# A change to a kernel

A Trainium2 kernel in Tile. Each change is traced through the code before it is run; then its result is given, and at the end why.

## The inputs

From the reference program:

~~~python
D_MODEL = 1024
BATCH = 1
SEQ = 1024
DEPTH = 1
DEC_BATCH = 8
DEC_SEQ = 4
PAST_LEN = 8192
PAGE_SIZE = 128
D_MIX = D_MODEL
A_HEADS = 4
A_HEAD_DIM = D_MIX // 16
A_WIDTH = A_HEADS * A_HEAD_DIM
A_CHUNK = 128
B_HEADS = 8
B_KEY_DIM = D_MIX // 16
B_VAL_DIM = D_MIX // 16
B_KEY_WIDTH = B_HEADS * B_KEY_DIM
B_WIDTH = B_HEADS * B_VAL_DIM
B_CHUNK = 16
C_WIDTH = D_MIX // 4
C_CONV = 31
D_FF = 4 * D_MODEL
N_IN = 2 * A_WIDTH + 2 * B_KEY_WIDTH + 2 * B_WIDTH + 2 * C_WIDTH
EPS = 1e-6
kernel_name = "hybrid_gmlp_hgrn2_conformer_adaln_step"
_first_inputs = setup_inputs
_narrow_inputs = setup_inputs
~~~

The reference program's inputs, by name, type and shape:

~~~text
x_prompt: float32 [1, 1024, 1024]
x_sample: float32 [8, 4, 1024]
state_hgrn: float32 [1, 8, 8, 64, 64]
state_conv: float32 [1, 8, 30, 256]
c_prompt: float32 [1, 1024]
c_sample: float32 [8, 1024]
w_ada: float32 [1, 1024, 6144]
b_ada: float32 [1, 6144]
g_pre_mix: float32 [1, 1024]
g_post_mix: float32 [1, 1024]
g_pre_mlp: float32 [1, 1024]
g_post_mlp: float32 [1, 1024]
w_in: float32 [1, 1024, 3072]
a_ln_g: float32 [1, 256]
a_ln_b: float32 [1, 256]
a_w_s: float32 [1, 4, 128, 128]
a_b_s: float32 [1, 4, 128]
b_lb: float32 [1, 512]
b_gn_g: float32 [1, 512]
c_w_dw: float32 [1, 31, 256]
c_b_dw: float32 [1, 256]
c_ln_g: float32 [1, 256]
c_ln_b: float32 [1, 256]
w_out: float32 [1, 1024, 1024]
w_up: float32 [1, 1024, 4096]
w_down: float32 [1, 4096, 1024]
~~~

## The kernel

This version passes the check below. Parts that the changes do not touch are left out, as marked.

~~~python
from contextlib import ExitStack
import concourse.bass as bass
import concourse.tile as tile
from concourse import mybir
from concourse._compat import with_exitstack
F32 = mybir.dt.float32
F32R = mybir.dt.float32r
I32 = mybir.dt.int32
AF = mybir.ActivationFunctionType
ALU = mybir.AluOpType
NCH = 3
CW = 352
NT = NCH * CW
NP = 1024
NS = 32
EPS = 1e-6
N_E = 16
T_GROUP = 3.57
V_BADA, V_GPM, V_GOM, V_GPL, V_GOL, V_GN, V_WDW, V_BDW, V_LNG, V_LNB, V_LB = (
    0, 48, 56, 64, 72, 80, 84, 146, 148, 150, 152)
V_N = 156
K_ID, K_ONE, K_BLK, K_MEAN, K_EPS, K_N = 0, 128, 256, 384, 512, 513
M_C64, M_TRIL, M_S4, M_SEQ, M_N = 0, 64, 192, 224, 232
class Metered:
    def __init__(self, eng, price, credit, key):
        self._eng, self._price, self._credit, self._key = eng, price, credit, key
    def __getattr__(self, op):
        f = getattr(self._eng, op)
        def call(**kw):
            out = kw["out"]
            n = 1
            for x in out.shape[1:]:
                n *= x
            self._credit[self._key] -= self._price(op, n, kw)
            return f(**kw)
        return call
def dve_price(op, n, kw):
    if op == "reciprocal":
        return 0.1 + n * 6.25e-3
    if op in ("tensor_scalar", "tensor_copy"):
        return 0.07 + n * 0.55e-3
    return 0.07 + n * 1.04e-3
def act_price(op, n, kw):
    return 0.1 + n * 0.83e-3
def pe_price(op, n, kw):
    if op == "transpose":
        return 0.11
    x = kw["lhsT"]
    if x.dtype == F32R:
        return 0.0
    p, m = x.shape[0], x.shape[1]
    if p == 128 and m > 64:
        return max(0.21, n * 1.68e-3)
    return max(0.03, n * 0.5e-3 if m <= 32 else n * 0.9e-3)
@with_exitstack
def trunk_kernel(ctx: ExitStack, tc: tile.TileContext, xT, cT, wada0, wada, vec, cst, msk, win, wout, wup,
# ... lines 57 to 59 left out
    credit = {"dve": 0.0, "act": 0.0, "pe": 0.0}
    PE = Metered(nc.tensor, pe_price, credit, "pe")
    ACT = Metered(nc.scalar, act_price, credit, "act")
    DVE = Metered(nc.vector, dve_price, credit, "dve")
    POOL, SP = nc.gpsimd, nc.sync
    cp = ctx.enter_context(tc.tile_pool(name="cp", bufs=1))
    wp = ctx.enter_context(tc.tile_pool(name="wp", bufs=2))
    hp = ctx.enter_context(tc.tile_pool(name="hp", bufs=6))
    ep = ctx.enter_context(tc.tile_pool(name="ep", bufs=N_E))
    sp = ctx.enter_context(tc.tile_pool(name="sp", bufs=3))
    pm = ctx.enter_context(tc.tile_pool(name="pm", bufs=3, space=bass.MemoryType.PSUM))
    pb = ctx.enter_context(tc.tile_pool(name="pb", bufs=5, space=bass.MemoryType.PSUM))
    dp = ctx.enter_context(tc.tile_pool(name="dp", bufs=1, space=bass.MemoryType.DRAM))
    mixer = ExitStack()
    mp = mixer.enter_context(tc.tile_pool(name="mp", bufs=1))
    def r(ap):
        return ap.bitcast(F32R)
    def full(name):
        return ep.tile([128, NT], F32, tag="e", name=name)
    held = [0]
    def drop(n=1):
        held[0] -= n
    def room(n=1):
        return held[0] + n <= N_E
    def e(name):
        while not room():
            step(T_GROUP)
        held[0] += 1
        return full(name)
    def e3(name):
        return ep.tile([128, 3, CW], F32, tag="e", name=name)
    def rs(name):
        return sp.tile([128, 512], F32, tag="rs", name=name)
    def bank(name):
        return pb.tile([128, 512], F32, tag="b", name=name)
    queues = {"first": [], "recur": [], "stage": [], "ada": [], "conv": []}
    due = dict.fromkeys(queues, 0.0)
    clock = [0.0]
    def add_task(kind, gen):
        queues[kind].append(gen)
    def step(t):
        clock[0] += t
        for k in ("dve", "act"):
            credit[k] = min(credit[k] + t, t)
        credit["pe"] = min(0.45 * t, 1.7)
        again = True
        while again:
            again = False
            for kind, q in queues.items():
                if q and due[kind] <= clock[0] and min(credit.values()) > 0:
                    try:
                        due[kind] = clock[0] + (next(q[0]) or 0.0)
                    except StopIteration:
                        q.pop(0)
                    again = True
                    break
    def finish():
        while any(queues.values()):
            step(T_GROUP)
    cst_t = cp.tile([128, K_N], F32, name="cst_t")
    SP.dma_start(out=cst_t, in_=cst)
    csT = mp.tile([128, 8, 32], F32, name="csT")
    SP.dma_start(out=csT, in_=cT)
    vec_t = cp.tile([128, V_N], F32, name="vec_t")
    SP.dma_start(out=vec_t, in_=vec)
    msk_t = cp.tile([128, M_N], I32, name="msk_t")
    ident = cst_t[:, K_ID:K_ID + 128]
    ones = cst_t[:, K_ONE:K_ONE + 128]
    blk = cst_t[:, K_BLK:K_BLK + 128]
    mean256 = cst_t[:, K_MEAN:K_MEAN + 128]
    eps = cst_t[:, K_EPS:K_EPS + 1]
    def vc(o, n):
        return vec_t[:, o:o + n]
    jobs = []
    ready = []
# ... lines 135 to 156 left out
    raws = []
    def fetch():
        if jobs:
            src, shape = jobs.pop(0)
            raw = wp.tile(shape, F32, tag="raw", name="raw", bufs=3)
            SP.dma_start(out=raw, in_=src)
            raws.append((raw, shape))
    def split_next():
        if not raws:
            fetch()
        if not raws:
            return
        raw, shape = raws.pop(0)
        n_w[0] += 1
        pool = wpools[n_w[0] % len(wpools)]
        hi = pool.tile(shape, F32, tag="whi", name="whi")
        lo = pool.tile(shape, F32, tag="wlo", name="wlo")
        ACT.copy(out=r(hi), in_=raw)
        DVE.tensor_tensor(out=r(lo), in0=raw, in1=hi, op=ALU.subtract)
        ready.append((hi, lo))
        while jobs and len(raws) < 2:
            fetch()
    def weights():
        while not ready:
            split_next()
        w = ready.pop(0)
        while len(ready) < len(wpools) // 3 + 1 and (raws or jobs):
            split_next()
        return w
    def product(ps, w, xs, nk, first=True, last=True):
        hi, lo = w
        for k in range(nk):
            xh, xl = xs(k)
            a, b = first and k == 0, last and k == nk - 1
            PE.matmul(out=ps, lhsT=r(hi(k)), rhs=r(xh), start=a, stop=False)
            PE.matmul(out=ps, lhsT=r(hi(k)), rhs=r(xl), start=False, stop=False)
            PE.matmul(out=ps, lhsT=r(lo(k)), rhs=r(xh), start=False, stop=b)
    def pm_tile():
        return pm.tile([128, CW], F32, tag="m", name="pmt")
    mod = cp.tile([128, 48, 9], F32, name="mod")
    scT = mp.tile([128, 8, 32], F32, name="scT")
    def add_bada(pt, m, n):
        sp_ = 8 if n == 2 else 4
        DVE.tensor_tensor(
            out=mod[:, m:m + sp_ * n, :].rearrange("p (v i) n -> p v i n", v=n)[:, :, 0:4, :], in0=pt,
            in1=vc(V_BADA + m, sp_ * n).rearrange("p (v i o) -> p v i o", v=n, o=1)[:, :, 0:4, :].to_broadcast(
                [128, n, 4, 9]), op=ALU.add)
    def ada_load(j):
        ts = []
        for kk in range(4):
            raw = ep.tile([128, 2, 512], F32, tag="e", name="rawada")
            SP.dma_start(out=raw, in_=wada0[j, kk])
            ts.append(raw)
        return ts
    def ada_product(raws, sb):
        ps = pb.tile([128, 128], F32, tag="b", name="adaps")
        for kk in range(4):
            for k2 in range(2):
                for g in range(4):
                    PE.matmul(out=ps[32 * g:32 * g + 32, :], lhsT=scT[:, 2 * kk + k2, :],
                              rhs=raws[kk][:, k2, g * 128:g * 128 + 128], start=(kk + k2 == 0),
                              stop=(kk == 3 and k2 == 1), skip_group_check=True)
        ACT.copy(out=sb, in_=ps)
    def ada_turn(sb, half):
        pt = pb.tile([128, 2, 128], F32, tag="b", name="adapt")
        for jj in range(2):
            PE.transpose(out=pt[:, jj, :], in_=sb[:, jj, :], identity=ident)
        add_bada(pt.rearrange("p v (i n) -> p v i n", n=32)[:, :, :, 0:9], 4 * half, 2)
        DVE.scalar_tensor_tensor(out=G1[:, 4 * half:4 * half + 4, :], in0=mod[:, 8 + 4 * half:12 + 4 * half, :],
                                 scalar=1.0, in1=bc9(V_GPM)[:, 4 * half:4 * half + 4, :], op0=ALU.add, op1=ALU.mult)
    def ada(q):
        ps = bank("adaps")
        for k in range(8):
            while not room(4):
                yield 2.0
            raws = [e("rawada") for h2 in range(2)]
            for h2 in range(2):
                SP.dma_start(out=raws[h2][:, 0:1024], in_=wada[q - 1, k, h2])
            yield 7.0
            for j in range(4):
                PE.matmul(out=ps[32 * j:32 * j + 32, :], lhsT=scT[:, k, :],
                          rhs=raws[j // 2][:, (j % 2) * 512:(j % 2) * 512 + 512],
                          start=(k == 0), stop=(k == 7), skip_group_check=True)
            drop(2)
            yield
        while not room(3):
            yield 2.0
        sb = e("adasb")
        ACT.copy(out=sb[:, 0:512], in_=ps)
        yield 3.0
        pt = pb.tile([128, 4, 128], F32, tag="b", name="adapt")
        for i in range(4):
            PE.transpose(out=pt[:, i, :], in_=sb[:, i * 128:(i + 1) * 128], identity=ident)
        add_bada(pt.rearrange("p i (j n) -> p j i n", n=32)[:, :, :, 0:9], 16 * q, 4)
        drop()
        yield
    def bc9(o):
        return vc(o, 8).rearrange("p (k o) -> p k o", o=1).to_broadcast([128, 8, 9])
    def scale_vec(v, o, name):
        t = cp.tile([128, 8, 9], F32, name=name)
        DVE.scalar_tensor_tensor(out=t, in0=mod[:, 8 * v:8 * v + 8, :], scalar=1.0, in1=bc9(o),
                                 op0=ALU.add, op1=ALU.mult)
        return t
    def gate_vec(v, o, name):
        t = cp.tile([128, 8, 9], F32, name=name)
        DVE.tensor_tensor(out=t, in0=mod[:, 8 * v:8 * v + 8, :], in1=bc9(o), op=ALU.mult)
        return t
    KK = ((0, 3), (3, 3), (6, 2))
    def rstd_tile(name):
        return sp.tile([128, CW], F32, tag="rstd", name=name, bufs=2)
    def rstd_from(ps):
        t = rstd_tile("rstd")
        ACT.activation(out=t, in_=ps, func=AF.Sqrt, scale=1.0 / 1024, bias=eps)
        DVE.reciprocal(out=t, in_=t)
        return t
    def sum_squares(src, box):
        sq = hc("sq")
        for kk, (k0, n) in enumerate(KK):
# ... lines 275 to 280 left out
        ps = pb.tile([128, CW], F32, tag="b", name="stps")
        PE.matmul(out=ps, lhsT=ones, rhs=sq[:, 0, :], start=True, stop=True)
        box.append(rstd_from(ps))
        yield
    def seqs(ap):
        n = ap.shape[1]
        return ap[:, :, 1:9].rearrange("p k (b o) -> p k b o", o=1).to_broadcast([128, n, 8, 4])
    def b4(ap):
        return ap.rearrange("p k (b t) -> p k b t", t=4)
    def normed(c, src, rstd, G):
        w = CW if c < 2 else CW - NS
        for kk, (k0, n) in enumerate(KK):
            t = src(kk)
            for i in range(n):
                DVE.scalar_tensor_tensor(out=t[:, i, 0:w], in0=t[:, i, 0:w], scalar=G[:, k0 + i, 0:1],
                                         in1=rstd[:, 0:w], op0=ALU.mult, op1=ALU.mult)
            if c == 2:
                DVE.tensor_tensor(out=t[:, 0:n, w:], in0=t[:, 0:n, w:], in1=rep(rstd[:, w:], n), op=ALU.mult)
                DVE.tensor_tensor(out=b4(t[:, 0:n, w:]), in0=b4(t[:, 0:n, w:]), in1=seqs(G[:, k0:k0 + n, :]),
                                  op=ALU.mult)
            yield kk
    def modulated(c, src, rstd, G, sh, hi, lo):
        w = CW if c < 2 else CW - NS
        for kk in normed(c, src, rstd, G):
# ... lines 305 to 321 left out
            yield
    def rep(ap, n):
        return ap.rearrange("p (o t) -> p o t", o=1).to_broadcast([ap.shape[0], n, ap.shape[1]])
    def hc(name):
        return hp.tile([128, 8, CW], F32, tag="c", name=name)
    def load3(src, name):
        ts = []
        for kk, (k0, n) in enumerate(KK):
            t = e3(f"{name}{kk}")
            SP.dma_start(out=t[:, 0:n, :], in_=src[:, k0:k0 + n, :])
            ts.append(t)
        return lambda kk: ts[kk][:, 0:KK[kk][1], :]
    ACT.activation(out=scT, in_=csT, func=AF.Sigmoid)
    DVE.tensor_tensor(out=scT, in0=scT, in1=csT, op=ALU.mult)
    xs_in = [load3(xT[c], f"x{c}_") for c in range(NCH)]
    for c in range(NCH):
        ps = pb.tile([128, CW], F32, tag="b", name="stps")
        sq = hc("sq")
        for kk, (k0, n) in enumerate(KK):
            ACT.activation(out=sq[:, k0:k0 + n, :], in_=xs_in[c](kk), func=AF.Square)
        for k in range(8):
            PE.matmul(out=ps, lhsT=ones, rhs=sq[:, k, :], start=(k == 0), stop=(k == 7))
        rstd = rstd_from(ps)
        for kk, (k0, n) in enumerate(KK):
            DVE.tensor_tensor(out=xs_in[c](kk), in0=xs_in[c](kk), in1=rep(rstd, n), op=ALU.mult)
    G1 = cp.tile([128, 8, 9], F32, name="G1")
    ada_sb = ep.tile([128, 2, 2, 128], F32, tag="e", name="ada_sb")
    for jj in range(2):
        ada_product(ada_load(2 * jj), ada_sb[:, 0, jj, :])
    w_first = [weights()]
    w_first.append(ready.pop(0))
    ada_raw = ada_load(1)
    SP.dma_start(out=msk_t, in_=msk)
    h = [(hc(f"h{c}hi"), hc(f"h{c}lo")) for c in range(NCH)]
    sh1 = mod[:, 0:8, :]
    def first_h(k, c):
        w = CW if c < 2 else CW - NS
        u = xs_in[c](k // 3)[:, k % 3, :]
        hi, lo = h[c][0][:, k, :], h[c][1][:, k, :]
        if k % 2:
            ACT.activation(out=u[:, 0:w], in_=u[:, 0:w], func=AF.Identity, scale=G1[:, k, 0:1], bias=sh1[:, k, 0:1])
        else:
            DVE.tensor_scalar(out=u[:, 0:w], in0=u[:, 0:w], scalar1=G1[:, k, 0:1], scalar2=sh1[:, k, 0:1],
                              op0=ALU.mult, op1=ALU.add)
        if c == 2:
            us = u[:, w:].rearrange("p (b t) -> p b t", t=4)
            for v, op in ((G1, ALU.mult), (sh1, ALU.add)):
                DVE.tensor_tensor(out=us, in0=us, in1=v[:, k, 1:9].rearrange("p (b o) -> p b o", o=1).to_broadcast(
                    [128, 8, 4]), op=op)
        ACT.copy(out=r(hi), in_=u)
        DVE.tensor_tensor(out=r(lo), in0=u, in1=hi, op=ALU.subtract)
    def first_blocks(evacs):
        pss = [[pm_tile() for c in range(NCH)], [pb.tile([128, CW], F32, tag="b", name="pmt2") for c in range(NCH)]]
        raw = ada_raw
        for k in range(8):
            if k % 4 == 0:
                ada_turn(ada_sb[:, k // 4], k // 4)
            if k in (2, 3):
                ada_product(raw, ada_sb[:, 1, k - 2, :])
                raw = ada_load(3) if k == 2 else None
            for c in range(NCH):
                first_h(k, c)
                for m in range(2):
                    hi, lo = w_first[m]
                    product(pss[m][c], (lambda i: hi[:, k, :], lambda i: lo[:, k, :]),
                            lambda i: (h[c][0][:, k, :], h[c][1][:, k, :]), 1, k == 0, k == 7)
        for m in range(2):
            for c in range(NCH):
                evacs[m](c, pss[m][c])
                step(T_GROUP / 3)
    wT = mp.tile([128, 4, 128], F32, name="wT")
    wTs = mp.tile([32, 4, 32], F32, name="wTs")
    aw_t = ep.tile([128, 4, 128], F32, tag="e", name="aw_t")
    aws_t = mp.tile([32, 4, 32], F32, name="aws_t")
    SP.dma_start(out=aw_t, in_=aw)
    SP.dma_start(out=aws_t, in_=aws)
    POOL.memset(wT, 0.0)
    POOL.memset(wTs, 0.0)
    DVE.copy_predicated(out=wT, mask=rep(msk_t[:, M_TRIL:M_TRIL + 128], 4), data=aw_t)
    DVE.copy_predicated(out=wTs, mask=rep(msk_t[0:32, M_TRIL:M_TRIL + 32], 4), data=aws_t)
    lbw = cp.tile([128, 4, 4], F32, name="lbw")
    lb, omlb, lse, lsr = (lbw[:, i, :] for i in range(4))
    DVE.tensor_tensor(out=lse, in0=vc(V_LB, 4), in1=vc(V_LB, 4), op=ALU.subtract)
    ACT.activation(out=lse, in_=lse, func=AF.Exp)
    DVE.reciprocal(out=lsr, in_=lse)
    DVE.tensor_tensor(out=lse, in0=lse, in1=lsr, op=ALU.mult)
    DVE.tensor_tensor(out=lb, in0=lse, in1=lse, op=ALU.subtract)
    DVE.tensor_scalar(out=omlb, in0=lb, scalar1=-1.0, scalar2=1.0, op0=ALU.mult, op1=ALU.add)
    def in_block(evac):
        hi, lo = weights()
        for c in range(NCH):
            ps = pm_tile()
            product(ps, (lambda k: hi[:, k, :], lambda k: lo[:, k, :]),
                    lambda k: (h[c][0][:, k, :], h[c][1][:, k, :]), 8)
            evac(c, ps)
            step(T_GROUP)
    def ch(t, c):
        return t[:, c * CW:(c + 1) * CW]
    ys = [None] * 8
    cvx = []
    cvq = []
    cva = [None, None]
    cvhist = mp.tile([128, 2, 8, 34], F32, name="cvhist")
    SP.dma_start(out=cvhist[:, :, :, 0:30], in_=sconv)
# ... lines 426 to 431 left out
        SP.dma_start(out=cvp[:, j, :], in_=x[:, 1024:1054])
# ... lines 433 to 452 left out
    def conv_blocks(j):
        sg, x = e(f"cvsg{j}"), e(f"cvx{j}")
        POOL.memset(x[:, 0:30], 0.0)
        cvx.append(x)
        def ev_gate(c, ps):
            ACT.activation(out=ch(sg, c), in_=ps, func=AF.Sigmoid)
        def ev_a(c, ps):
            w = CW if c < 2 else CW - NS
            DVE.tensor_tensor(out=x[:, 30 + c * CW:30 + c * CW + w], in0=ps[:, 0:w],
                              in1=sg[:, c * CW:c * CW + w], op=ALU.mult)
            if c == 2:
                DVE.tensor_tensor(out=cvhist[:, j, :, 30:34], in0=ps[:, w:].rearrange("p (b t) -> p b t", t=4),
                                  in1=sg[:, NP:].rearrange("p (b t) -> p b t", t=4), op=ALU.mult)
        if j:
            in_block(ev_gate)
            in_block(ev_a)
            SP.dma_start(out=cvs, in_=cvhist[:, :, :, 4:34])
        else:
            first_blocks((ev_gate, ev_a))
        drop()
        add_task("conv", conv_taps(j))
    def conv_tail():
        while not room(3):
            yield 2.0
        sq = [e(f"y{6 + j}") for j in range(2)]
        yield 4.0
        for c in range(NCH):
            mu = pb.tile([128, CW], F32, tag="b", name="cmu")
# ... lines 481 to 487 left out
        for c in range(NCH):
            vv = pb.tile([128, CW], F32, tag="b", name="cvv")
# ... lines 490 to 507 left out
    d1 = mp.tile([128, NT], F32, name="d1")
    POOL.memset(d1, 0.0)
    at_s = mp.tile([64, 32], F32, name="at_s")
    POOL.memset(at_s, 0.0)
    vx = mp.tile([64, 8, 64], F32, name="vx")
    POOL.memset(vx, 0.0)
    hg_o = mp.tile([128, 4, 64], F32, name="hg_o")
    def starts(t):
        return (t[:, 0:NP].rearrange("p (a i) -> p a i", i=16)[:, :, 0:1],
                t[:, NP:].rearrange("p (a i) -> p a i", i=4)[:, :, 0:1])
    kq_free = [0]
    qq_free = [0]
    def pair_blocks(p):
        st = {"f": e("f")}
        sts.append(st)
        def ev_f(c, ps):
            ACT.activation(out=ch(st["f"], c), in_=ps, func=AF.Sigmoid)
        in_block(ev_f)
        add_task("stage", stage(p, st))
        q = e("q")
        def ev_q(c, ps):
            sg = rs("sgq")[:, 0:CW]
            ACT.activation(out=sg, in_=ps, func=AF.Sigmoid)
            DVE.scalar_tensor_tensor(out=ch(q, c), in0=ps, scalar=0.125, in1=sg, op0=ALU.mult, op1=ALU.mult)
        in_block(ev_q)
        st["q"] = q
        vf = e("vf")
        def ev_i(c, ps):
            ACT.copy(out=ch(vf, c), in_=ps)
        in_block(ev_i)
        st["vf"] = vf
        add_task("recur", recur(p, st))
    def gate_block(p):
        gq = e("gq")
        def ev_g(c, ps):
            sg = rs("sgg")[:, 0:CW]
            ACT.activation(out=sg, in_=ps, func=AF.Sigmoid)
            DVE.tensor_tensor(out=ch(gq, c), in0=ps, in1=sg, op=ALU.mult)
        in_block(ev_g)
        sts[p]["g"] = gq
    sts = []
    def stage(p, st):
        TT = DVE.tensor_tensor
# ... lines 551 to 554 left out
        kq = e("k")
# ... lines 556 to 560 left out
        P = f
        DVE.tensor_tensor_scan(out=P, data0=f, data1=d1, initial=0.0, op0=ALU.mult, op1=ALU.add)
# ... lines 563 to 568 left out
        dec = mp.tile([128, 80], F32, tag="dec", name="dec", bufs=2)
        T16 = P[:, 0:NP].rearrange("p (a s i) -> p a s i", s=2, i=16)[:, :, :, 15]
        D32, D64, rTa = dec[:, 0:32], dec[:, 32:48], dec[:, 48:80]
        DVE.reciprocal(out=rTa, in_=T16[:, :, 0])
# ... lines 573 to 575 left out
        def bc(ap, n):
            return ap.rearrange("p a (s o) -> p a s o", o=1).to_broadcast([128, 16, 2, n])
        def bc1(ap, n):
            return ap.rearrange("p (a o) -> p a o", o=1).to_broadcast([128, ap.shape[1], n])
        AB = lambda t, half: t[:, :, 0::2, 16 * half:16 * half + 16]
# ... lines 581 to 588 left out
        KQ = mp.tile([128, 1536], F32, tag="kq", name="KQ")
        K64 = KQ[:, 0:NP].rearrange("p (a s i) -> p a s i", s=2, i=32)
        KA = KQ[:, NP:].rearrange("p (a i) -> p a i", i=32)
# ... lines 592 to 597 left out
        kps = mp.tile([128, NS], F32, tag="kps", name="kps", bufs=2)
        TT(out=kps.rearrange("p (b t) -> p b t", t=4), in0=kq[:, NP:].rearrange("p (b t) -> p b t", t=4),
           in1=bc1(Ts, 4), op=ALU.mult)
        Tsc = mp.tile([128, 8], F32, tag="Tsc", name="Tsc", bufs=2)
        DVE.tensor_copy(out=Tsc, in_=Ts)
        st.update(kq=kq, KQ=KQ, kps=kps, Tsc=Tsc, dec=dec)
# ... lines 604 to 607 left out
        QQ = mp.tile([128, 16, 3, 32], F32, tag="qq", name="QQ")
# ... lines 609 to 621 left out
    def by_head(out, ps, i):
        for hh in range(2):
            for x in range(2):
                ACT.copy(out=out[64 * hh:64 * hh + 64, 8 * i + x:8 * i + 8:2, :],
                         in_=ps[64 * x:64 * x + 64, :, 64 * hh:64 * hh + 64])
    def sample_by_head(out, src):
        ps = pb.tile([32, 128], F32, tag="b", name="shps")
        PE.transpose(out=ps, in_=src, identity=ident)
        for hh in range(2):
            ACT.copy(out=out[32 * hh:32 * hh + 32, :], in_=ps[:, 64 * hh:64 * hh + 64])
    def expand(vs):
        DVE.copy_predicated(
            out=vx, mask=msk_t[0:64, M_SEQ:M_SEQ + 8].rearrange("p (b o) -> p b o", o=1).to_broadcast([64, 8, 64]),
            data=vs.rearrange("p (o v) -> p o v", o=1).to_broadcast([64, 8, 64]))
    def recur(p, st):
        s0t = mp.tile([128, 8, 64], F32, tag="s0", name="s0t")
        SP.dma_start(out=s0t, in_=s0[:, p])
        vf = st.pop("vf")
        vt = vf[:, 0:NP].rearrange("p (b v) -> p b v", v=64)
        for i in range(2):
            ps = pb.tile([128, 4, 128], F32, tag="b", name="vtps")
# ... lines 643 to 647 left out
        vs = mp.tile([64, 64], F32, tag="vs", name="vs", bufs=2)
# ... lines 649 to 653 left out
        KQ, k2, dec, kps, Tsc = st["KQ"], st["kq"], st["dec"], st["kps"], st["Tsc"]
        D64 = dec[:, 32:48]
        kt = KQ[:, 0:NP].rearrange("p (b v) -> p b v", v=64)
        for i in range(2):
            ps = pb.tile([128, 4, 128], F32, tag="b", name="ktps")
# ... lines 659 to 663 left out
        ks = mp.tile([64, 64], F32, tag="ks", name="ks", bufs=2)
# ... lines 665 to 670 left out
        sc = [pb.tile([128, 8, 64], F32, tag="b", name=f"sc{i}") for i in range(2)]
# ... lines 672 to 682 left out
        scs = pb.tile([64, 32], F32, tag="b", name="scs")
# ... lines 684 to 692 left out
        DVE.copy_predicated(out=at_s, mask=msk_t[0:64, M_S4:M_S4 + 32], data=scs)
        yield
        us = [pb.tile([128, 8, 64], F32, tag="b", name=f"us{i}") for i in range(2)]
# ... lines 696 to 703 left out
        S = q2[:, 0:NP].rearrange("p (b v) -> p b v", v=64)
# ... lines 705 to 713 left out
        ob = [pb.tile([128, 8, 64], F32, tag="b", name=f"ob{i}") for i in range(2)]
# ... lines 715 to 731 left out
        oo, sq = k2, vf
# ... lines 733 to 740 left out
        uss = pb.tile([128, 8, 64], F32, tag="b", name="uss")
# ... lines 742 to 744 left out
        os_ = pb.tile([128, NS], F32, tag="b", name="os_")
# ... lines 746 to 757 left out
        DVE.tensor_tensor(out=s0t, in0=s0t, in1=uss, op=ALU.add)
# ... lines 759 to 762 left out
        for c in range(NCH):
            ps = pb.tile([128, CW], F32, tag="b", name="gnps")
# ... lines 765 to 778 left out
    def gmlp():
        vt = []
        vts = mp.tile([32, 256], F32, name="gvts")
        rows = e("rows")[:, 0:768].rearrange("p (a v) -> p a v", v=128)
        SP.dma_start(out=rows, in_=arows)
        lnb_t = rows[:, 0:4, :].rearrange("p (a j) v -> p a (j v)", a=2)
        absb_t = rows[:, 4:6, :]
        mv = mp.tile([128, 9, 2], F32, name="gmv")
        bst = mp.tile([128, 9, 6], F32, name="gbst")
# ... lines 788 to 790 left out
            def ev_v(c, ps):
                ACT.activation(out=ch(vf, c), in_=ps, func=AF.Gelu)
            in_block(ev_v)
            vfs.append(vf)
        def by_token():
# ... lines 796 to 798 left out
            for g0 in range(0, 8, 2):
                ps = pb.tile([128, 2, 256], F32, tag="b", name="gvps")
# ... lines 801 to 810 left out
            ps = pb.tile([32, 256], F32, tag="b", name="gvsps")
# ... lines 812 to 837 left out
        us = []
        def mix(j):
            if True:
                y = us[j]
                ys[j] = y
                for i in range(2):
                    ps = pb.tile([128, 4, 128], F32, tag="b", name="gmps")
                    for g in range(4):
                        for hh in range(2):
                            PE.matmul(out=ps[64 * hh:64 * hh + 64, g, :],
                                      lhsT=vt[i][:, g, 128 * j + 64 * hh:128 * j + 64 * hh + 64],
                                      rhs=wT[:, 2 * j + hh, :], start=True, stop=True, skip_group_check=True)
                    yv = y[:, 512 * i:512 * i + 512]
                    t = rs("gmt").rearrange("p (g t) -> p g t", t=128)
                    DVE.tensor_tensor(out=t, in0=ps, in1=rep(absb_t[:, j, :], 4), op=ALU.add)
                    DVE.tensor_tensor(out=yv, in0=yv, in1=t.rearrange("p g t -> p (g t)"), op=ALU.mult)
                    yield
                ps = pb.tile([128, NS], F32, tag="b", name="gmsp")
                for hh in range(2):
                    PE.matmul(out=ps[64 * hh:64 * hh + 64, :],
                              lhsT=vts[:, 128 * j + 64 * hh:128 * j + 64 * hh + 64],
                              rhs=wTs[:, 2 * j + hh, :], start=True, stop=True, skip_group_check=True)
                yv = y[:, NP:]
                t = mp.tile([128, 8, 4], F32, tag="gmts", name="gmts")
                DVE.tensor_tensor(out=t, in0=ps.rearrange("p (b t) -> p b t", t=4),
                                  in1=rep(absb_t[:, j, 0:4], 8), op=ALU.add)
                DVE.tensor_tensor(out=yv, in0=yv, in1=t.rearrange("p b t -> p (b t)"), op=ALU.mult)
                drop(3 * j)
                yield
        for j in range(2):
            u = e(f"gu{j}")
            def ev_u(c, ps):
                ACT.activation(out=ch(u, c), in_=ps, func=AF.Gelu)
            in_block(ev_u)
            us.append(u)
            add_task("first", mix(j))
    conv_blocks(0)
    add_task("ada", ada(1))
    add_task("ada", ada(2))
    for p in range(4):
        pair_blocks(p)
        if p == 0:
            conv_blocks(1)
        gate_block(p)
    gmlp()
    finish()
    mixer.close()
    e2 = ctx.enter_context(tc.tile_pool(name="e2", bufs=5))
    w2 = ctx.enter_context(tc.tile_pool(name="w2", bufs=1))
# ... lines 887 to 891 left out
    x1d = dp.tile([NCH, 128, 8, CW], F32, name="x1d")
    h2 = [None] * NCH
    ysp = [None] * NCH
    def split_y(c):
        hi, lo = hc(f"yh{c}"), hc(f"yl{c}")
        for k in (6, 7, 2, 3, 4, 0, 1, 5):
            y = ch(ys[k], c)
            ACT.copy(out=r(hi[:, k, :]), in_=y)
            DVE.tensor_tensor(out=r(lo[:, k, :]), in0=y, in1=hi[:, k, :], op=ALU.subtract)
            yield
        ysp[c] = lambda k: (hi[:, k, :], lo[:, k, :])
    def blocks_of(ts):
        return lambda kk: ts[kk][:, 0:KK[kk][1], :], lambda m: ts[m // 3][:, m % 3, :]
    def extra(name):
        return e2.tile([128, 3, CW], F32, tag="e2", name=name)
    def after_mix(c, src):
        box = []
        for d in sum_squares(src, box):
            yield d
        for kk in normed(c, src, box.pop(), Go1):
            k0, n = KK[kk]
            xr = extra("xr")
            SP.dma_start(out=xr[:, 0:n, :], in_=xT[c][:, k0:k0 + n, :])
            yield 3.0
            DVE.tensor_tensor(out=src(kk), in0=src(kk), in1=xr[:, 0:n, :], op=ALU.add)
            POOL.dma_start(out=x1d[c, :, k0:k0 + n, :], in_=src(kk))
            yield
        for d in sum_squares(src, box):
            yield d
        hi, lo = hc(f"h2{c}hi"), hc(f"h2{c}lo")
        for d in modulated(c, src, box.pop(), G2, sh2, hi, lo):
            yield d
        h2[c] = (hi, lo)
    add_task("first", split_y(0))
    finish()
    for c in range(NCH):
        src, o = blocks_of([(e3 if c < 2 else extra)(f"o{c}") for kk in KK])
        while ysp[c] is None:
            step(T_GROUP)
        for m in range(8):
            hi, lo = weights()
            ps = pm_tile()
            product(ps, (lambda k: hi[:, k, :], lambda k: lo[:, k, :]), ysp[c], 8)
            ACT.copy(out=o(m), in_=ps)
            step(T_GROUP)
            if m == 4 and c < 2:
                add_task("first", split_y(c + 1))
        add_task("recur", after_mix(c, src))
    acc = [None] * NCH
    def up_group(w, a, c):
        hi, lo = w
        ps = pm_tile()
        product(ps, (lambda k: hi[:, k, :], lambda k: lo[:, k, :]),
                lambda k: (h2[c][0][:, k, :], h2[c][1][:, k, :]), 8)
        ah, al = a
        t = rs("relu")[:, 0:CW]
        ACT.activation(out=t, in_=ps, func=AF.Relu)
        s2 = rs("rsq")[:, 0:CW]
        DVE.tensor_tensor(out=s2, in0=t, in1=t, op=ALU.mult)
        ACT.activation(out=r(ch(ah, c)), in_=t, func=AF.Square)
        DVE.tensor_tensor(out=r(ch(al, c)), in0=s2, in1=ch(ah, c), op=ALU.subtract)
        step(T_GROUP)
    def down_group(w, mm, m, acts, c, j):
        hi, lo = w
        ps = pm_tile()
        product(ps, (lambda k: hi[:, mm, k, :], lambda k: lo[:, mm, k, :]),
                lambda k: (ch(acts[k][0], c), ch(acts[k][1], c)), 4)
        a = acc[c][1](m)
        if j == 0:
            ACT.copy(out=a, in_=ps)
        else:
            DVE.tensor_tensor(out=a, in0=a, in1=ps, op=ALU.add)
        step(T_GROUP / 2)
    def after_ff(c):
        src = acc[c][0]
        x1 = hc("x1")
        SP.dma_start(out=x1, in_=x1d[c])
        box = []
        for d in sum_squares(src, box):
            yield d
        for kk in normed(c, src, box.pop(), Go2):
            k0, n = KK[kk]
            DVE.tensor_tensor(out=src(kk), in0=src(kk), in1=x1[:, k0:k0 + n, :], op=ALU.add)
            SP.dma_start(out=yT[c, :, k0:k0 + n, :], in_=src(kk))
            yield
    for j in range(8):
        acts = [(full("ah"), full("al")) for f in range(4)]
        if j == 0:
            for cs in ((0, 1), (2,)):
                for c in cs:
                    while h2[c] is None:
                        step(T_GROUP)
                    for f in range(4):
                        up_group(weights(), acts[f], c)
                if cs[0] == 0:
                    for c in range(NCH):
                        acc[c] = blocks_of([(extra if (c, kk) == (2, 2) else e3)("acc") for kk in range(3)])
                for m2 in range(4):
# ... lines 990 to 1015 left out
_OUTS = [
# ... lines 1017 to 1019 left out
def _pack(f):
    import numpy as np
    def by_feature(v):
        return np.asarray(v).reshape(-1, 128).T
    def blocks(w):
        k, m = w.shape
        return w.reshape(k // 128, 128, m // 128, 128).transpose(2, 1, 0, 3)
# ... lines 1027 to 1032 left out
    c[1:9] = f["c_sample"]
    a["cT"] = c.reshape(32, 8, 128).transpose(2, 1, 0)
    wa = f["w_ada"][0]
    a["wada0"] = wa[:, 0:2048].reshape(4, 2, 128, 4, 512).transpose(3, 0, 2, 1, 4)
    a["wada"] = wa[:, 2048:].reshape(8, 128, 2, 2, 1024).transpose(2, 0, 3, 1, 4)
    a["vec"] = np.concatenate([
        by_feature(f["b_ada"][0]), by_feature(f["g_pre_mix"][0]), by_feature(f["g_post_mix"][0]),
# ... lines 1040 to 1053 left out
    msk = z((128, M_N), np.int32)
# ... lines 1055 to 1073 left out
    aws = z((8, 4, 4, 8, 4), np.float32)
# ... lines 1075 to 1078 left out
    bias = f["a_b_s"][0].reshape(2, 2, 128).transpose(1, 0, 2)
    a["arows"] = np.concatenate([np.broadcast_to(rows, (128, 4, 128)), np.repeat(bias, 64, axis=0)], axis=1)
    return {k: np.ascontiguousarray(v) for k, v in a.items()}
def _unpack(o):
    import numpy as np
    y = o["yT"].transpose(0, 3, 2, 1).reshape(NT, 1024)
    return (
        np.ascontiguousarray(y[0:NP]).reshape(1, NP, 1024),
        np.ascontiguousarray(y[NP:]).reshape(8, 4, 1024),
        np.ascontiguousarray(o["hgp"].reshape(2, 64, 4, 64).transpose(2, 0, 1, 3)).reshape(1, 1, 8, 64, 64),
        np.ascontiguousarray(o["hgs"].reshape(2, 64, 4, 8, 64).transpose(3, 2, 0, 1, 4)).reshape(1, 8, 8, 64, 64),
        np.ascontiguousarray(o["cvp"].transpose(2, 1, 0)).reshape(1, 1, 30, 256),
        np.ascontiguousarray(o["cvs"].transpose(2, 3, 1, 0)).reshape(1, 8, 30, 256),
        np.ascontiguousarray(o["gvs"]).reshape(1, 8, 4, 256),
    )
def kernel(**inputs):
# ... lines 1095 to 1100 left out
    for name, a in arrays.items():
        aps[name] = nc.dram_tensor(f"in_{name}", a.shape, mybir.dt.from_np(a.dtype), kind="ExternalInput").ap()
    for name, shape in _OUTS:
        aps[name] = nc.dram_tensor(f"out_{name}", shape, F32, kind="ExternalOutput").ap()
# ... lines 1105 to 1109 left out
~~~

## The check

Each version is built for the chip and then run in the instruction-level simulator with its race detector on. The run must end, and the outputs must be finite and agree with the reference within bounds. A version can fail by a data race, a semaphore race, a deadlock, NaN or inf, wrong values, a read of memory that it has not written, or a refusal by the build. The simulator fills memory that was never written with NaN and refuses most reads of bytes that still belong to an earlier tile. Tile gives a tile its slot at its first write; tiles of one tag take their slots in the order in which the code first writes them, while other ready work may be reordered; a deadlock over slots is found when the kernel is built. The race detector takes semaphore waits and drains, with what follows from them, as order. Queue order serves between TensorE's matmuls and transposes, except in the row-tile case below; on another engine it does not order a compute instruction's write after an earlier compute instruction's read, whatever the distance. It also counts as data races, when nothing orders them, two engines on one PSUM bank and 32-partition quadrant, reads included; two matmuls from different row tiles of one tiling mode into one bank and quadrant; and two Pool instructions in which different Q7 cores both read or both write the same 16 partitions, the cores being counted from each operand's start partition. A wait on an engine's compute instruction covers its earlier compute instructions. Most reads of SBUF or PSUM bytes last written under another tensor's name are refused, padding included.

## Change 1, to the kernel above

~~~diff
--- before.py
+++ after.py
@@ -83,7 +83,7 @@
         return held[0] + n <= N_E
     def e(name):
         while not room():
-            step(T_GROUP)
+            step(T_GROUP / 2)
         held[0] += 1
         return full(name)
     def e3(name):
@@ -93,20 +93,31 @@
     def bank(name):
         return pb.tile([128, 512], F32, tag="b", name=name)
     queues = {"first": [], "recur": [], "stage": [], "ada": [], "conv": []}
+    uses = {"conv": ("dve",), "ada": ("pe",)}
     due = dict.fromkeys(queues, 0.0)
-    clock = [0.0]
+    clock = [0.0, 0.0]
     def add_task(kind, gen):
-        queues[kind].append(gen)
+        def w(g, n=gen.__name__):
+            print(f"{clock[0]:8.1f} start {n}", held[0])
+            t0 = clock[0]
+            ws = 0
+            for d in g:
+                if d: ws += 1
+                yield d
+            print(f"{clock[0]:8.1f} end {n} took {clock[0]-t0:.1f} waits {ws}", held[0])
+        print(f"{clock[0]:8.1f} add {gen.__name__}", {k: len(v) for k, v in queues.items()})
+        queues[kind].append(w(gen))
     def step(t):
+        t += max(0.0, clock[1] - credit["pe"])
         clock[0] += t
         for k in ("dve", "act"):
-            credit[k] = min(credit[k] + t, t)
-        credit["pe"] = min(0.45 * t, 1.7)
+            credit[k] = min(credit[k] + t, t + 1.0)
+        credit["pe"] = clock[1] = min(credit["pe"] + 0.5 * t, 1.0)
         again = True
         while again:
             again = False
             for kind, q in queues.items():
-                if q and due[kind] <= clock[0] and min(credit.values()) > 0:
+                if q and due[kind] <= clock[0] and all(credit[k] > 0 for k in uses.get(kind, credit)):
                     try:
                         due[kind] = clock[0] + (next(q[0]) or 0.0)
                     except StopIteration:
@@ -114,8 +125,9 @@
                     again = True
                     break
     def finish():
+        print(f"{clock[0]:8.1f} finish", {k: len(v) for k, v in queues.items()})
         while any(queues.values()):
-            step(T_GROUP)
+            step(T_GROUP / 2)
     cst_t = cp.tile([128, K_N], F32, name="cst_t")
     SP.dma_start(out=cst_t, in_=cst)
     csT = mp.tile([128, 8, 32], F32, name="csT")
@@ -191,39 +203,49 @@
             PE.matmul(out=ps, lhsT=r(hi(k)), rhs=r(xh), start=a, stop=False)
             PE.matmul(out=ps, lhsT=r(hi(k)), rhs=r(xl), start=False, stop=False)
             PE.matmul(out=ps, lhsT=r(lo(k)), rhs=r(xh), start=False, stop=b)
+    def product8(ps, w, xs):
+        hi, lo = w
+        product(ps, (lambda k: hi[:, k, :], lambda k: lo[:, k, :]), xs, 4, True, False)
+        step(T_GROUP / 2)
+        product(ps, (lambda k: hi[:, k + 4, :], lambda k: lo[:, k + 4, :]), lambda k: xs(k + 4), 4, False, True)
     def pm_tile():
         return pm.tile([128, CW], F32, tag="m", name="pmt")
     mod = cp.tile([128, 48, 9], F32, name="mod")
     scT = mp.tile([128, 8, 32], F32, name="scT")
-    def add_bada(pt, m, n):
-        sp_ = 8 if n == 2 else 4
-        DVE.tensor_tensor(
-            out=mod[:, m:m + sp_ * n, :].rearrange("p (v i) n -> p v i n", v=n)[:, :, 0:4, :], in0=pt,
-            in1=vc(V_BADA + m, sp_ * n).rearrange("p (v i o) -> p v i o", v=n, o=1)[:, :, 0:4, :].to_broadcast(
-                [128, n, 4, 9]), op=ALU.add)
-    def ada_load(j):
-        ts = []
-        for kk in range(4):
-            raw = ep.tile([128, 2, 512], F32, tag="e", name="rawada")
-            SP.dma_start(out=raw, in_=wada0[j, kk])
-            ts.append(raw)
-        return ts
-    def ada_product(raws, sb):
+    def add_bada(pt, m, n, nb, apart):
+        at = lambda t: t.rearrange("p (v i) n -> p v i n", v=n)[:, :, 0:nb, :]
+        e_ = m + apart * n
+        DVE.tensor_tensor(out=at(mod[:, m:e_, :]), in0=pt,
+                          in1=at(vc(V_BADA + m, e_ - m).rearrange("p (k o) -> p k o", o=1)).to_broadcast(
+                              [128, n, nb, 9]), op=ALU.add)
+    def ada_load(s):
+        at = []
+        if s % 2 == 0:
+            ts = [(full("rawada")[:, 0:1024].rearrange("p (k n) -> p k n", n=512), 2) for i in range(4)]
+        else:
+            ts = [(mp.tile([128, 3, 512], F32, tag=tag, name="rawada"), 3) for tag in ("kq", "qq")]
+            ts.append((full("rawada")[:, 0:1024].rearrange("p (k n) -> p k n", n=512), 2))
+        k0 = 0
+        for t, n in ts:
+            SP.dma_start(out=t, in_=wada0[s, :, k0:k0 + n, :])
+            at += [t[:, i, :] for i in range(n)]
+            k0 += n
+        return at
+    def ada_first(raws):
         ps = pb.tile([128, 128], F32, tag="b", name="adaps")
-        for kk in range(4):
-            for k2 in range(2):
-                for g in range(4):
-                    PE.matmul(out=ps[32 * g:32 * g + 32, :], lhsT=scT[:, 2 * kk + k2, :],
-                              rhs=raws[kk][:, k2, g * 128:g * 128 + 128], start=(kk + k2 == 0),
-                              stop=(kk == 3 and k2 == 1), skip_group_check=True)
+        for k in range(8):
+            for g in range(4):
+                PE.matmul(out=ps[32 * g:32 * g + 32, :], lhsT=scT[:, k, :], rhs=raws[k][:, g * 128:g * 128 + 128],
+                          start=(k == 0), stop=(k == 7), skip_group_check=True)
+        return ps
+    def ada_turn(ps, s):
+        sb = mp.tile([128, 128], F32, tag="adasb", name="adasb")
         ACT.copy(out=sb, in_=ps)
-    def ada_turn(sb, half):
-        pt = pb.tile([128, 2, 128], F32, tag="b", name="adapt")
-        for jj in range(2):
-            PE.transpose(out=pt[:, jj, :], in_=sb[:, jj, :], identity=ident)
-        add_bada(pt.rearrange("p v (i n) -> p v i n", n=32)[:, :, :, 0:9], 4 * half, 2)
-        DVE.scalar_tensor_tensor(out=G1[:, 4 * half:4 * half + 4, :], in0=mod[:, 8 + 4 * half:12 + 4 * half, :],
-                                 scalar=1.0, in1=bc9(V_GPM)[:, 4 * half:4 * half + 4, :], op0=ALU.add, op1=ALU.mult)
+        pt = pb.tile([128, 2, 2, 32], F32, tag="b", name="adapt")
+        PE.transpose(out=pt.rearrange("p v i n -> p (v i n)"), in_=sb, identity=ident)
+        add_bada(pt[:, :, :, 0:9], 2 * s, 2, 2, 8)
+        DVE.scalar_tensor_tensor(out=G1[:, 2 * s:2 * s + 2, :], in0=mod[:, 8 + 2 * s:10 + 2 * s, :],
+                                 scalar=1.0, in1=bc9(V_GPM)[:, 2 * s:2 * s + 2, :], op0=ALU.add, op1=ALU.mult)
     def ada(q):
         ps = bank("adaps")
         for k in range(8):
@@ -247,7 +269,7 @@
         pt = pb.tile([128, 4, 128], F32, tag="b", name="adapt")
         for i in range(4):
             PE.transpose(out=pt[:, i, :], in_=sb[:, i * 128:(i + 1) * 128], identity=ident)
-        add_bada(pt.rearrange("p i (j n) -> p j i n", n=32)[:, :, :, 0:9], 16 * q, 4)
+        add_bada(pt.rearrange("p i (j n) -> p j i n", n=32)[:, :, :, 0:9], 16 * q, 4, 4, 4)
         drop()
         yield
     def bc9(o):
@@ -334,87 +356,107 @@
     ACT.activation(out=scT, in_=csT, func=AF.Sigmoid)
     DVE.tensor_tensor(out=scT, in0=scT, in1=csT, op=ALU.mult)
     xs_in = [load3(xT[c], f"x{c}_") for c in range(NCH)]
+    x_s = mp.tile([128, 8, NS], F32, tag="s0", name="x_s")
+    SP.dma_start(out=x_s, in_=xT[2, :, :, CW - NS:])
+    ada_raw = ada_load(0)
+    fetch()
+    fetch()
+    ada_next = ada_load(1)
+    SP.dma_start(out=msk_t, in_=msk)
+    sqs = [hc(f"sq{c}") for c in range(NCH)]
     for c in range(NCH):
-        ps = pb.tile([128, CW], F32, tag="b", name="stps")
-        sq = hc("sq")
         for kk, (k0, n) in enumerate(KK):
-            ACT.activation(out=sq[:, k0:k0 + n, :], in_=xs_in[c](kk), func=AF.Square)
+            ACT.activation(out=sqs[c][:, k0:k0 + n, :], in_=xs_in[c](kk), func=AF.Square)
+    pss = [pb.tile([128, CW], F32, tag="b", name="stps") for c in range(NCH)]
+    for c in range(NCH):
         for k in range(8):
-            PE.matmul(out=ps, lhsT=ones, rhs=sq[:, k, :], start=(k == 0), stop=(k == 7))
-        rstd = rstd_from(ps)
-        for kk, (k0, n) in enumerate(KK):
-            DVE.tensor_tensor(out=xs_in[c](kk), in0=xs_in[c](kk), in1=rep(rstd, n), op=ALU.mult)
+            PE.matmul(out=pss[c], lhsT=ones, rhs=sqs[c][:, k, :], start=(k == 0), stop=(k == 7))
+    rstds = [sp.tile([128, 512], F32, tag="rs", name="rstd")[:, 0:CW] for c in range(NCH)]
+    for c in range(NCH):
+        ACT.activation(out=rstds[c], in_=pss[c], func=AF.Sqrt, scale=1.0 / 1024, bias=eps)
+    for c in range(NCH):
+        DVE.reciprocal(out=rstds[c], in_=rstds[c])
+    DVE.tensor_tensor(out=x_s, in0=x_s, in1=rep(rstds[2][:, CW - NS:], 8), op=ALU.mult)
     G1 = cp.tile([128, 8, 9], F32, name="G1")
-    ada_sb = ep.tile([128, 2, 2, 128], F32, tag="e", name="ada_sb")
-    for jj in range(2):
-        ada_product(ada_load(2 * jj), ada_sb[:, 0, jj, :])
-    w_first = [weights()]
-    w_first.append(ready.pop(0))
-    ada_raw = ada_load(1)
-    SP.dma_start(out=msk_t, in_=msk)
+    split_next()
+    split_next()
+    w_first = [ready.pop(0) for m in range(2)]
     h = [(hc(f"h{c}hi"), hc(f"h{c}lo")) for c in range(NCH)]
     sh1 = mod[:, 0:8, :]
     def first_h(k, c):
         w = CW if c < 2 else CW - NS
-        u = xs_in[c](k // 3)[:, k % 3, :]
-        hi, lo = h[c][0][:, k, :], h[c][1][:, k, :]
-        if k % 2:
-            ACT.activation(out=u[:, 0:w], in_=u[:, 0:w], func=AF.Identity, scale=G1[:, k, 0:1], bias=sh1[:, k, 0:1])
-        else:
-            DVE.tensor_scalar(out=u[:, 0:w], in0=u[:, 0:w], scalar1=G1[:, k, 0:1], scalar2=sh1[:, k, 0:1],
-                              op0=ALU.mult, op1=ALU.add)
-        if c == 2:
-            us = u[:, w:].rearrange("p (b t) -> p b t", t=4)
-            for v, op in ((G1, ALU.mult), (sh1, ALU.add)):
-                DVE.tensor_tensor(out=us, in0=us, in1=v[:, k, 1:9].rearrange("p (b o) -> p b o", o=1).to_broadcast(
-                    [128, 8, 4]), op=op)
+        u = xs_in[c](k // 3)[:, k % 3, 0:w]
+        hi, lo = h[c][0][:, k, 0:w], h[c][1][:, k, 0:w]
+        DVE.scalar_tensor_tensor(out=u, in0=u, scalar=G1[:, k, 0:1], in1=rstds[c][:, 0:w], op0=ALU.mult, op1=ALU.mult)
+        ACT.activation(out=r(hi), in_=u, func=AF.Identity, bias=sh1[:, k, 0:1], scale=1.0)
+        DVE.scalar_tensor_tensor(out=r(lo), in0=u, scalar=sh1[:, k, 0:1], in1=hi, op0=ALU.add, op1=ALU.subtract)
+    def first_h_sample(k, n):
+        u = x_s[:, k:k + n, :]
+        hi, lo = h[2][0][:, k:k + n, CW - NS:], h[2][1][:, k:k + n, CW - NS:]
+        DVE.tensor_tensor(out=b4(u), in0=b4(u), in1=seqs(G1[:, k:k + n, :]), op=ALU.mult)
+        DVE.tensor_tensor(out=b4(u), in0=b4(u), in1=seqs(sh1[:, k:k + n, :]), op=ALU.add)
         ACT.copy(out=r(hi), in_=u)
         DVE.tensor_tensor(out=r(lo), in0=u, in1=hi, op=ALU.subtract)
     def first_blocks(evacs):
         pss = [[pm_tile() for c in range(NCH)], [pb.tile([128, CW], F32, tag="b", name="pmt2") for c in range(NCH)]]
-        raw = ada_raw
-        for k in range(8):
-            if k % 4 == 0:
-                ada_turn(ada_sb[:, k // 4], k // 4)
-            if k in (2, 3):
-                ada_product(raw, ada_sb[:, 1, k - 2, :])
-                raw = ada_load(3) if k == 2 else None
+        def products(k):
             for c in range(NCH):
-                first_h(k, c)
                 for m in range(2):
                     hi, lo = w_first[m]
                     product(pss[m][c], (lambda i: hi[:, k, :], lambda i: lo[:, k, :]),
                             lambda i: (h[c][0][:, k, :], h[c][1][:, k, :]), 1, k == 0, k == 7)
+        raws, after = ada_raw, ada_next
+        ps = ada_first(raws)
+        for s in range(4):
+            ada_turn(ps, s)
+            for c in range(NCH):
+                if c == 2:
+                    first_h_sample(2 * s, 2)
+                first_h(2 * s, c)
+            products(2 * s)
+            for c in range(NCH):
+                first_h(2 * s + 1, c)
+            if s < 3:
+                raws, after = after, ada_load(s + 2) if s < 2 else None
+                ps = ada_first(raws)
+            products(2 * s + 1)
+        credit.update(dve=0.0, act=0.0, pe=0.0)
         for m in range(2):
             for c in range(NCH):
                 evacs[m](c, pss[m][c])
                 step(T_GROUP / 3)
     wT = mp.tile([128, 4, 128], F32, name="wT")
     wTs = mp.tile([32, 4, 32], F32, name="wTs")
-    aw_t = ep.tile([128, 4, 128], F32, tag="e", name="aw_t")
     aws_t = mp.tile([32, 4, 32], F32, name="aws_t")
-    SP.dma_start(out=aw_t, in_=aw)
-    SP.dma_start(out=aws_t, in_=aws)
     POOL.memset(wT, 0.0)
     POOL.memset(wTs, 0.0)
-    DVE.copy_predicated(out=wT, mask=rep(msk_t[:, M_TRIL:M_TRIL + 128], 4), data=aw_t)
-    DVE.copy_predicated(out=wTs, mask=rep(msk_t[0:32, M_TRIL:M_TRIL + 32], 4), data=aws_t)
+    def masked_aw():
+        aw_t = e("aw_t")
+        SP.dma_start(out=aw_t[:, 0:512], in_=aw.rearrange("p h t -> p (h t)"))
+        SP.dma_start(out=aws_t, in_=aws)
+        yield 5.0
+        DVE.copy_predicated(out=wT, mask=rep(msk_t[:, M_TRIL:M_TRIL + 128], 4),
+                            data=aw_t[:, 0:512].rearrange("p (h t) -> p h t", h=4))
+        DVE.copy_predicated(out=wTs, mask=rep(msk_t[0:32, M_TRIL:M_TRIL + 32], 4), data=aws_t)
+        drop()
+        yield
     lbw = cp.tile([128, 4, 4], F32, name="lbw")
     lb, omlb, lse, lsr = (lbw[:, i, :] for i in range(4))
-    DVE.tensor_tensor(out=lse, in0=vc(V_LB, 4), in1=vc(V_LB, 4), op=ALU.subtract)
-    ACT.activation(out=lse, in_=lse, func=AF.Exp)
-    DVE.reciprocal(out=lsr, in_=lse)
-    DVE.tensor_tensor(out=lse, in0=lse, in1=lsr, op=ALU.mult)
-    DVE.tensor_tensor(out=lb, in0=lse, in1=lse, op=ALU.subtract)
-    DVE.tensor_scalar(out=omlb, in0=lb, scalar1=-1.0, scalar2=1.0, op0=ALU.mult, op1=ALU.add)
+    def lower_bound():
+        DVE.tensor_tensor(out=lse, in0=vc(V_LB, 4), in1=vc(V_LB, 4), op=ALU.subtract)
+        ACT.activation(out=lse, in_=lse, func=AF.Exp)
+        DVE.reciprocal(out=lsr, in_=lse)
+        DVE.tensor_tensor(out=lse, in0=lse, in1=lsr, op=ALU.mult)
+        DVE.tensor_tensor(out=lb, in0=lse, in1=lse, op=ALU.subtract)
+        DVE.tensor_scalar(out=omlb, in0=lb, scalar1=-1.0, scalar2=1.0, op0=ALU.mult, op1=ALU.add)
+        yield
     def in_block(evac):
-        hi, lo = weights()
+        w = weights()
         for c in range(NCH):
             ps = pm_tile()
-            product(ps, (lambda k: hi[:, k, :], lambda k: lo[:, k, :]),
-                    lambda k: (h[c][0][:, k, :], h[c][1][:, k, :]), 8)
+            product8(ps, w, lambda k: (h[c][0][:, k, :], h[c][1][:, k, :]))
             evac(c, ps)
-            step(T_GROUP)
+            step(T_GROUP / 2)
     def ch(t, c):
         return t[:, c * CW:(c + 1) * CW]
     ys = [None] * 8
@@ -871,6 +913,7 @@
             in_block(ev_u)
             us.append(u)
             add_task("first", mix(j))
+    add_task("first", lower_bound())
     conv_blocks(0)
     add_task("ada", ada(1))
     add_task("ada", ada(2))
@@ -878,6 +921,8 @@
         pair_blocks(p)
         if p == 0:
             conv_blocks(1)
+        if p == 1:
+            add_task("first", masked_aw())
         gate_block(p)
     gmlp()
     finish()
@@ -927,22 +972,20 @@
     for c in range(NCH):
         src, o = blocks_of([(e3 if c < 2 else extra)(f"o{c}") for kk in KK])
         while ysp[c] is None:
-            step(T_GROUP)
+            step(T_GROUP / 2)
         for m in range(8):
-            hi, lo = weights()
+            w = weights()
             ps = pm_tile()
-            product(ps, (lambda k: hi[:, k, :], lambda k: lo[:, k, :]), ysp[c], 8)
+            product8(ps, w, ysp[c])
             ACT.copy(out=o(m), in_=ps)
-            step(T_GROUP)
+            step(T_GROUP / 2)
             if m == 4 and c < 2:
                 add_task("first", split_y(c + 1))
         add_task("recur", after_mix(c, src))
     acc = [None] * NCH
     def up_group(w, a, c):
-        hi, lo = w
         ps = pm_tile()
-        product(ps, (lambda k: hi[:, k, :], lambda k: lo[:, k, :]),
-                lambda k: (h2[c][0][:, k, :], h2[c][1][:, k, :]), 8)
+        product8(ps, w, lambda k: (h2[c][0][:, k, :], h2[c][1][:, k, :]))
         ah, al = a
         t = rs("relu")[:, 0:CW]
         ACT.activation(out=t, in_=ps, func=AF.Relu)
@@ -950,7 +993,7 @@
         DVE.tensor_tensor(out=s2, in0=t, in1=t, op=ALU.mult)
         ACT.activation(out=r(ch(ah, c)), in_=t, func=AF.Square)
         DVE.tensor_tensor(out=r(ch(al, c)), in0=s2, in1=ch(ah, c), op=ALU.subtract)
-        step(T_GROUP)
+        step(T_GROUP / 2)
     def down_group(w, mm, m, acts, c, j):
         hi, lo = w
         ps = pm_tile()
@@ -980,7 +1023,7 @@
             for cs in ((0, 1), (2,)):
                 for c in cs:
                     while h2[c] is None:
-                        step(T_GROUP)
+                        step(T_GROUP / 2)
                     for f in range(4):
                         up_group(weights(), acts[f], c)
                 if cs[0] == 0:
@@ -1033,7 +1076,7 @@
     c[1:9] = f["c_sample"]
     a["cT"] = c.reshape(32, 8, 128).transpose(2, 1, 0)
     wa = f["w_ada"][0]
-    a["wada0"] = wa[:, 0:2048].reshape(4, 2, 128, 4, 512).transpose(3, 0, 2, 1, 4)
+    a["wada0"] = wa[:, 0:2048].reshape(8, 128, 2, 4, 2, 128).transpose(3, 1, 0, 2, 4, 5).reshape(4, 128, 8, 512)
     a["wada"] = wa[:, 2048:].reshape(8, 128, 2, 2, 1024).transpose(2, 0, 3, 1, 4)
     a["vec"] = np.concatenate([
         by_feature(f["b_ada"][0]), by_feature(f["g_pre_mix"][0]), by_feature(f["g_post_mix"][0]),
~~~

### Trace

1. The diff in order.
- `e()`, `finish()` and the waiting loops call `step(T_GROUP / 2)`.
- `add_task` wraps generators with prints. `step` gets a PE carry in `clock[1]`, and a `uses` table narrows the credit test for "conv" and "ada".
- `product8` splits a K=8 product around a `step`, on tag "m".
- `add_bada`, `ada_load`, `ada_first` and `ada_turn` replace the ada start. They touch tags "e", "kq", "qq", the new "adasb", and "b".
- Statistics: three `sqs` (tag "c"), three `rstds` (tag "rs"), and `x_s` (tag "s0").
- `first_h`, `first_h_sample` and `first_blocks` are rewritten.
- `masked_aw` and `lower_bound` become "first" tasks.
- `_pack` repacks `wada0`.

2. Does the packing match the reader? `reshape(8,128,2,4,2,128)` gives axes k, p, v, s, i, col. The transpose `(3,1,0,2,4,5)` gives s, p, k, v, i, col, stored as [4,128,8,512], so g = 2v+i and the block is 8v+2s+i. `ada_first` puts group g on partitions 32g..32g+31. The transpose yields free index 32g+n, which is exactly `pt[128,2,2,32]` as (v,i,n). At s=0 `add_bada(…,0,2,2,8)` covers mod 0..15 in two groups of 8 and takes blocks 0,1,8,9. At s=1 it takes 2,3,10,11, and at s=3 it takes 6,7,14,15 from `mod[:,6:22]`. The bias slice has the same shape, [128,2,2,1] broadcast to 9. G1 reads mod 8+2s and 9+2s, just written. For `ada(q)`, groups of four out of sixteen give the old indices. The layout agrees.

3. Do the ada matmuls break a PSUM rule? `start=(k == 0)` is set once per column group. The Trainium skill's PSUM page says that on trn2 first_mm clears the bank only over the quadrants written, so the four groups, one quadrant each, do not clear one another. K is 128 throughout, so no different row tiles are involved.

4. Banks of tag "b", five slots: three `stps`, then adaps(0), then adapt(0). The three `pmt2` tiles follow in `products(0)`, after the `stps` were read by Sqrt. adaps(1) reuses adaps(0)'s slot, which was copied in `ada_turn(ps, 0)`. Middle trip, s=1: adaps(1) goes to `adasb`, adapt(1) is written, then adaps(2). The last trip issues no further load. Three pmt2 plus two is five, and no release lies behind a later write. Tag "m" has three tiles in three slots.

5. Slots of tag "e": nine x tiles, four from load 0, one from load 1, and `cvx0` by its memset make 15 of 16. `ada_load(2)` at s=0 needs four: one is free, and three come from load 0, whose matmuls were issued before the loop. `ada_load(3)` at s=1 takes "kq" and "qq" again after load 1's matmuls, plus one "e" freed by load 0 or load 1. Load 2 is consumed at s=1 and load 3 at s=2. No cycle appears. The "kq" and "qq" tiles are [128,3,512], the same 6144 bytes as KQ and QQ.

6. Tag "c", six slots: the three `sqs` are finished by the statistics matmuls before the sixth h tile is written. Tag "rs", three slots: the `rstds` are last read in `first_h(7, ·)`, and later `rs` tiles come after that in code order. `x_s` on "s0" ends with `first_h_sample(6, 2)`, before any `s0t`.

7. Are values kept? u becomes x·G·rstd, hi is the rounded u+sh, and lo is (u+sh)−hi, so the rounding of hi is recovered in lo. For c=2, w=320, and `first_h_sample` writes columns 320..351 for k and k+1 before `products(2s)`. Its source is `x_s`, loaded from `xT[2, :, :, CW - NS:]` and multiplied by the rstd of those columns. All 352 columns are written. DVE and ACT operands are in SBUF, with [128,1] scalars, legal forms.

8. `product8`: a task runs inside an open accumulation group. Tasks allocate from `pb`, while the open group owns a `pm` bank, so no first_mm of a task clears its bits. The halves use start at k=0 and stop at k=7 (`xs(k + 4)`). At mid-group in the later phase, tag "c" holds ysp of c, ysp of c+1 and one h2 pair at most, or ysp 2 with two h2 pairs, which is six. `after_mix(c)` is added only after the loop.

9. Does `step` still end? Suppose credit pe is −5 and `clock[1]` is 1.0: t grows by 6, then pe rises by half of t each call until positive. DVE and ACT grow by t. The wrapper passes on each yield. `lower_bound` is first in the first-priority queue: at the first evacuation step t=1.19, act is about 0.8 and pe about 0.6, so it runs before any `stage` is added. `masked_aw` is queued in "first" before `mix`, and the queue is FIFO, so `wT` is filled before the mixing matmuls.

10. `masked_aw` calls `e("aw_t")` inside a task without a `room()` test. If held were 16, `step` would be re-entered and `next` would be called on a running generator, stopping the build. At that point the count holds `cvx0`, `cvx1`, conv tiles, up to two ada tiles, what pair 0 keeps, and f, q, vf, k, gq of pair 1. `ada` takes tiles only when four are free. About 64 us of blocks pass after `recur(0)` is added, so pair 0 should mostly be down to its y. An estimate is 11 to 14. The drops inside conv_taps, stage and recur are left out, so this stays open but is not shown to fail.

11. SBUF space. ep 16·4224 = 67584; hp 6·11264 = 67584; sp 6144+2816 = 8960; wp 7·4096 = 28672; together 172800. The printed cp tiles, padded, come to 6592 with three later vectors. The printed mp tiles are 32512 plus 512 for "adasb", 33024. The total is 212416 against about 212,800, so about 400 bytes remain. After `mixer.close()`, the later pools take mp's place. Hidden tiles could use the margin, but the printed lines fit.

12. `fetch(); fetch()` then two `split_next()` give two ready pairs. Three raw slots suffice, with a refill to two.

13. Forecast: no fault is certain. The riskiest new access is the reuse of "kq"/"qq"/"e" by the ada loads, closed by `ps = ada_first(raws)` being issued before each reload. The residual risks are the margin of about 400 bytes and the unguarded `e("aw_t")`. A pass is expected. The prints do not change the outputs.

Verdict before the run: it passes the check (chance of passing: 70 in 100).

### Result

The version passed the check.

## Why change 1 passed

A near version read memory that it had not written, or went out of bounds:

~~~text
RuntimeError: Attempt to read data for sbuf tensor mod_90 (id: 10) accessed memory that's partially uninitialized
~~~

From that version to this one:

~~~diff
--- before.py
+++ after.py
@@ -213,7 +213,7 @@
     mod = cp.tile([128, 48, 9], F32, name="mod")
     scT = mp.tile([128, 8, 32], F32, name="scT")
-    def add_bada(pt, m, n, nb):
+    def add_bada(pt, m, n, nb, apart):
         at = lambda t: t.rearrange("p (v i) n -> p v i n", v=n)[:, :, 0:nb, :]
-        e_ = m + 8 * n if nb < 8 and m + 8 * n <= 48 else m + nb * n
+        e_ = m + apart * n
         DVE.tensor_tensor(out=at(mod[:, m:e_, :]), in0=pt,
                           in1=at(vc(V_BADA + m, e_ - m).rearrange("p (k o) -> p k o", o=1)).to_broadcast(
@@ -244,5 +244,5 @@
         pt = pb.tile([128, 2, 2, 32], F32, tag="b", name="adapt")
         PE.transpose(out=pt.rearrange("p v i n -> p (v i n)"), in_=sb, identity=ident)
-        add_bada(pt[:, :, :, 0:9], 2 * s, 2, 2)
+        add_bada(pt[:, :, :, 0:9], 2 * s, 2, 2, 8)
         DVE.scalar_tensor_tensor(out=G1[:, 2 * s:2 * s + 2, :], in0=mod[:, 8 + 2 * s:10 + 2 * s, :],
                                  scalar=1.0, in1=bc9(V_GPM)[:, 2 * s:2 * s + 2, :], op0=ALU.add, op1=ALU.mult)
@@ -270,5 +270,5 @@
         for i in range(4):
             PE.transpose(out=pt[:, i, :], in_=sb[:, i * 128:(i + 1) * 128], identity=ident)
-        add_bada(pt.rearrange("p i (j n) -> p j i n", n=32)[:, :, :, 0:9], 16 * q, 4, 4)
+        add_bada(pt.rearrange("p i (j n) -> p j i n", n=32)[:, :, :, 0:9], 16 * q, 4, 4, 4)
         drop()
         yield
~~~

The delicate place is the slice end in `add_bada`. It fixes the distance between the groups written in `mod`: 8 for the first four turns, 4 for `ada(q)`. `e_ = m + apart * n` takes it from the caller. `ada(1)` spans 16 to 32 in four groups of four at distance 4, filling 16 to 31. `ada(2)` fills 32 to 47. The first turns fill 0 to 15.

The near version inferred the distance: `e_ = m + 8 * n if nb < 8 and m + 8 * n <= 48 else m + nb * n`. For `ada(1)`, 16 + 32 = 48 meets the test, so the distance became 8 and the groups went to 16–19, 24–27, 32–35 and 40–43. `ada(2)` reached 64, failed the test and wrote 32–47 properly. Blocks 20–23 and 28–31 were never written, and 24–27 held the products of blocks 20–23 with the bias of 24–27.

The message says that a read of `mod_90` met partially uninitialized memory. The reader is likely a `scale_vec` or `gate_vec` over those blocks; the calls are left out. The deciding rule is the checker's refusal of unwritten bytes, from the message; the indices come from the code. No chip run of the near version is shown.

The trace in hindsight. The forecast was right. Step 2 decided it: it carried `add_bada` through s=0, 1 and 3 and closed `ada(q)` with "groups of four out of sixteen give the old indices", which recounts as 16–31 and 32–47.

One clause is false: step 10's "`ada` takes tiles only when four are free". That holds for the two `rawada` tiles, behind `room(4)`; the `adasb` tile is taken behind `while not room(3)`. The forecast does not rest on it.

The result settles step 10's doubt over `e("aw_t")` and step 11's margin of about 400 bytes for this build and run. Both rested on left-out lines: step 10's "11 to 14" was an estimate, and step 11 could not see hidden tiles or `wpools`.

To carry over. When one slice helper serves callers with different group distances, compute its end index for every caller and check that the writes together cover all blocks read later.
